# A change to a kernel

A Trainium2 kernel in Tile. Each change is traced through the code before it is run; then its result is given, and at the end why.

## The inputs

From the reference program:

~~~python
D_MODEL = 2048
BATCH = 1
SEQ = 256
DEPTH = 2
GRID_W = 64
HEAD_DIM = 128
NA_HEADS = D_MODEL // HEAD_DIM
NA_WIN_ROWS = 8
NA_WIN_COLS = 16
DIL_GROUPS = ((128, 1), (512, 4), (2048, 16))
DIL_HEADS = 8
ROPE_THETA = 500000.0
ROPE_DIM = HEAD_DIM // 4
D_FF = 4 * D_MODEL
N_MIXERS = 2
BLOCK_Q = 128
EPS = 1e-6
NEG = -1e30
kernel_name = "hybrid_natten_dilated_encoder"
_drawn_inputs = setup_inputs
def setup_inputs(seed: int = 0) -> dict:
    key = jax.random.key(seed)
    ks = jax.random.split(key, 16)
    f32 = jnp.float32
    G = len(DIL_GROUPS)
    def w(k, shape, fan_in):
        return jax.random.normal(k, shape, f32) * (fan_in ** -0.5)
    def gain(k):
        return 1.0 + 0.02 * jax.random.normal(k, (D_MODEL,), f32)
    return {
        "x": jax.random.normal(ks[0], (BATCH, SEQ, D_MODEL), f32),
        "na_norm": gain(ks[1]),
        "na_wqkv": w(ks[2], (D_MODEL, 3 * NA_HEADS * HEAD_DIM), D_MODEL),
        "na_rpb": 0.1 * jax.random.normal(ks[3], (NA_HEADS, 2 * NA_WIN_ROWS - 1, 2 * NA_WIN_COLS - 1), f32),
        "na_wo": w(ks[4], (NA_HEADS * HEAD_DIM, D_MODEL), NA_HEADS * HEAD_DIM),
        "ffn0_norm": gain(ks[5]),
        "ffn0_w1": w(ks[6], (D_MODEL, D_FF), D_MODEL),
        "ffn0_w2": w(ks[7], (D_FF, D_MODEL), D_FF),
        "dil_norm": gain(ks[8]),
        "dil_wqkv": w(ks[9], (D_MODEL, G * 3 * DIL_HEADS * HEAD_DIM), D_MODEL),
        "dil_wo": w(ks[10], (DIL_HEADS * HEAD_DIM, D_MODEL), DIL_HEADS * HEAD_DIM),
        "ffn1_norm": gain(ks[11]),
        "ffn1_w1": w(ks[12], (D_MODEL, D_FF), D_MODEL),
        "ffn1_w2": w(ks[13], (D_FF, D_MODEL), D_FF),
        "final_norm": gain(ks[14]),
    }
def setup_inputs(seed=0):
    import zlib
    import numpy as np
    out = dict(_drawn_inputs(seed))
    spreads = {}
    factors = {'na_norm': 7.214,
     'na_rpb': 2.717,
     'ffn0_norm': 2.935,
     'dil_norm': 8.0,
     'ffn1_norm': 12.824,
     'final_norm': 7.816}
    for name, (base, spread) in spreads.items():
        noise = np.random.default_rng([zlib.crc32(name.encode()), seed]).standard_normal(out[name].shape)
        drawn = base * np.exp(spread * noise) if base else spread * noise
        out[name] = __import__('jax').numpy.asarray(drawn.astype(out[name].dtype))
    for name, factor in factors.items():
        out[name] = (out[name] * factor).astype(out[name].dtype)
    return out
~~~

## The kernel

This version passes the check below.

~~~python
from contextlib import ExitStack
import concourse.bass as bass
import concourse.tile as tile
from concourse import mybir
from concourse.masks import make_identity
from concourse._compat import with_exitstack
F32 = mybir.dt.float32
F32R = mybir.dt.float32r
AF = mybir.ActivationFunctionType
ALU = mybir.AluOpType
AX = mybir.AxisListType
P = 128
T = 256
D = 2048
KT = D // P
NB = D // 512
HD = 128
DFF = 8192
EPS = 1e-6
SCALE = HD ** -0.5
GRID_W = 64
ROWS = T // GRID_W
RPB = 15 * 31
class Step:
    def __init__(self, src, quarters):
        self.src = src
        self.quarters = quarters
        self.evac = []
        self.tasks = [[] for _ in range(4)]
        self.post = []
@with_exitstack
def tile_encoder(ctx: ExitStack, tc: tile.TileContext, ins, out):
    nc = tc.nc
    const = ctx.enter_context(tc.tile_pool(name="const", bufs=1))
    wpool = ctx.enter_context(tc.tile_pool(name="wpool", bufs=3))
    hlpool = ctx.enter_context(tc.tile_pool(name="hlpool", bufs=4))
    big = ctx.enter_context(tc.tile_pool(name="big", bufs=9))
    mid = ctx.enter_context(tc.tile_pool(name="mid", bufs=9))
    tmp = ctx.enter_context(tc.tile_pool(name="tmp", bufs=2))
    small = ctx.enter_context(tc.tile_pool(name="small", bufs=4))
    ps_acc = ctx.enter_context(tc.tile_pool(name="ps_acc", bufs=3, space=bass.MemoryType.PSUM))
    ps_misc = ctx.enter_context(tc.tile_pool(name="ps_misc", bufs=2, space=bass.MemoryType.PSUM))
    ctx.enter_context(tc.manual_schedule())
    x = const.tile([P, 2, D], F32, name="x")
    ident = const.tile([P, P], F32, name="ident")
    make_identity(nc, ident)
    gT = const.tile([P, 4, KT], F32, name="gT")
    namask = const.tile([P, GRID_W], F32, name="namask")
    rope_c = const.tile([32, T], F32, name="rope_c")
    rope_s = const.tile([32, T], F32, name="rope_s")
    x_in = ins["x"].rearrange("(t p) d -> p t d", p=P)
    steps = []
    def load(i):
        if i >= len(steps):
            return
        s = steps[i]
        s.w = wpool.tile([P, 4, 512], F32, name="w", tag="w")
        s.hi, s.lo = [None] * 2, [None] * 2
        if i == 0:
            for u in range(2):
                nc.sync.dma_start(s.w[:, 2 * u:2 * u + 2, :], s.src[:, 2 * u:2 * u + 2, :])
        else:
            nc.sync.dma_start(s.w, s.src)
    def prep(i, u):
        if i >= len(steps):
            return
        s = steps[i]
        hi = hlpool.tile([P, 2, 512], F32R, name="wh", tag="wh")
        lo = hlpool.tile([P, 2, 512], F32R, name="wl", tag="wl")
        part = s.w[:, 2 * u:2 * u + 2, :]
        nc.scalar.copy(hi, part)
        nc.vector.tensor_tensor(out=lo, in0=part, in1=hi.bitcast(F32), op=ALU.subtract)
        s.hi[u], s.lo[u] = hi, lo
    def block(w, k, c):
        return w[4 * k * P:4 * (k + 1) * P, c:c + 512].rearrange("(a p) n -> p a n", p=P)
    def split(dst_hi, dst_lo, src):
        nc.scalar.copy(dst_hi, src)
        nc.vector.tensor_tensor(out=dst_lo, in0=src, in1=dst_hi.bitcast(F32), op=ALU.subtract)
    def gemm_cols(w, col, xT, nk, done):
        acc = {}
        made = []
        for k in range(nk):
            def quarter(s, n, k=k):
                if k == 0:
                    if n % 2 == 0:
                        acc[n // 2] = ps_acc.tile([P, 2, 512], F32, name="acc", tag="acc")
                    js, parts = range(n // 2 * 2, n // 2 * 2 + 2), range(n % 2 * 2, n % 2 * 2 + 2)
                else:
                    js, parts = range(4), (n,)
                for j in js:
                    o = acc[j // 2][:, j % 2, :]
                    cs = slice(j * P, (j + 1) * P)
                    for a in parts:
                        xt = xT[k][:, a]
                        first = k == 0 and a == 0
                        last = k == nk - 1 and a == 3
                        nc.tensor.matmul(o, s.hi[a // 2][:, a % 2, cs], xt.rearrange("p h t -> p (h t)"),
                                         start=first, stop=False)
                        nc.tensor.matmul(o[:, :T], s.lo[a // 2][:, a % 2, cs], xt[:, 0, :],
                                         start=False, stop=last)
            s = Step(block(w, k, col), quarter)
            steps.append(s)
            made.append(s)
        for j in range(2):
            def ev(j=j):
                b = tmp.tile([P, 2, T], F32, name="b", tag="b", bufs=2)
                nc.scalar.copy(b, acc[j][:, :, T:])
                z = tmp.tile([P, 2, T], F32, name="z", tag="z", bufs=2)
                nc.vector.tensor_tensor(out=z, in0=acc[j][:, :, :T], in1=b, op=ALU.add)
                acc[("z", j)] = z
            made[-1].evac.append(ev)
        made[-1].post.append(lambda: done([acc[("z", j)] for j in range(2)]))
        return made
    def gemm_rows(w, col, xT, ks, acc, first_k, last_k):
        made = []
        for k in ks:
            def quarter(s, a, k=k):
                if k == first_k and a == 0:
                    acc[0] = ps_acc.tile([P, 2, 512], F32, name="acc", tag="acc")
                for tb in range(2):
                    o = acc[0][:, tb, :]
                    ts_ = slice(tb * P, (tb + 1) * P)
                    xh, xl = xT[k][:, a, 0, ts_], xT[k][:, a, 1, ts_]
                    wh, wl = s.hi[a // 2][:, a % 2, :], s.lo[a // 2][:, a % 2, :]
                    nc.tensor.matmul(o, xh, wh, start=(k == first_k and a == 0), stop=False)
                    nc.tensor.matmul(o, xh, wl, start=False, stop=False)
                    nc.tensor.matmul(o, xl, wh, start=False, stop=(k == last_k and a == 3))
            s = Step(block(w, k, col), quarter)
            steps.append(s)
            made.append(s)
        return made
    class Norm:
        def __init__(self, n, perm):
            self.n, self.perm = n, perm
            self.xT = [None] * NB
            self.ss = small.tile([P, 2, NB], F32, name="ss", tag="ss", bufs=2)
        def squares(self, c):
            for tb in range(2):
                junk = tmp.tile([P, 512], F32, name="junk", tag="p", bufs=5)
                nc.scalar.activation(junk, x[:, tb, c * 512:(c + 1) * 512], AF.Square,
                                     accum_out=self.ss[:, tb, c:c + 1])
        def transposes(self, c, half):
            self.tp = ps_misc.tile([P, 2, T], F32, name="misc", tag="misc")
            for a in range(2):
                kt = 4 * c + 2 * half + a
                for tb in range(2):
                    nc.tensor.transpose(self.tp[:, a, tb * P:(tb + 1) * P], x[:, tb, kt * P:(kt + 1) * P], ident)
        def parts(self, c, half):
            if half == 0:
                self.xT[c] = big.tile([P, 4, 2, T], F32R, name="xT", tag="big")
            xT = self.xT[c]
            for a in range(2 * half, 2 * half + 2):
                src = self.tp[:, a % 2, :]
                hi, lo = xT[:, a, 0, :], xT[:, a, 1, :]
                if self.perm:
                    src = src.rearrange("p (j s r) -> p r s j", s=4, r=4)
                    hi = hi.rearrange("p (r s j) -> p r s j", s=4, r=4)
                    lo = lo.rearrange("p (r s j) -> p r s j", s=4, r=4)
                g = gT[:, self.n, 4 * c + a:4 * c + a + 1]
                nc.scalar.activation(hi, src, AF.Copy, scale=g)
                if self.perm:
                    gx = tmp.tile([P, T], F32, name="gx", tag="p", bufs=5)
                    nc.vector.tensor_scalar(out=gx.rearrange("p (r s j) -> p r s j", s=4, r=4), in0=src,
                                            scalar1=g, scalar2=None, op0=ALU.mult)
                    nc.vector.tensor_tensor(out=xT[:, a, 1, :], in0=gx, in1=xT[:, a, 0, :].bitcast(F32),
                                            op=ALU.subtract)
                else:
                    nc.vector.scalar_tensor_tensor(out=lo, in0=src, scalar=g, in1=hi.bitcast(F32),
                                                   op0=ALU.mult, op1=ALU.subtract)
        def rstd(self):
            r = rsqrt_mean(self.ss)
            self.r = r
            self.rw = tmp.tile([P, 2, P], F32, name="rw", tag="p", bufs=5)
            nc.vector.tensor_copy(self.rw, r.unsqueeze(2).to_broadcast([P, 2, P]))
        def rows(self):
            self.bc_ps = ps_misc.tile([P, 2, T], F32, name="misc", tag="misc")
            for tb in range(2):
                nc.tensor.matmul(self.bc_ps[:, 0, tb * P:(tb + 1) * P], self.rw[:, tb, :], ident,
                                 start=True, stop=True)
        def rows_out(self):
            self.bc = small.tile([P, T], F32, name="rbc", tag="rbc", bufs=2)
            src, dst = self.bc_ps[:, 0, :], self.bc
            if self.perm:
                src = src.rearrange("p (j s r) -> p r s j", s=4, r=4)
                dst = dst.rearrange("p (r s j) -> p r s j", s=4, r=4)
            nc.vector.tensor_copy(dst, src)
        def cols(self):
            self.r_ps = ps_misc.tile([P, 2, T], F32, name="misc", tag="misc")
            for tb in range(2):
                nc.tensor.matmul(self.r_ps[:, 0, 2 * tb:2 * tb + 2], self.bc[:, tb * P:(tb + 1) * P],
                                 ident[:, 0:2], start=True, stop=True)
        def cols_out(self):
            self.r = small.tile([P, 2], F32, name="rstd", tag="rstd", bufs=2)
            nc.vector.tensor_copy(self.r, self.r_ps[:, 0, 0:4].rearrange("p (t u) -> p t u", u=2)[:, :, 0])
    def rsqrt_mean(ss):
        a = small.tile([P, 2], F32, name="ms", tag="ms", bufs=2)
        nc.vector.tensor_reduce(out=a, in_=ss, op=ALU.add, axis=AX.X)
        nc.vector.tensor_scalar(out=a, in0=a, scalar1=1.0 / D, scalar2=EPS, op0=ALU.mult, op1=ALU.add)
        r = small.tile([P, 2], F32, name="rstd", tag="rstd", bufs=2)
        nc.scalar.sqrt(r, a)
        nc.vector.reciprocal(r, r)
        u = small.tile([P, 2], F32, name="ru", tag="ru", bufs=2)
        nc.vector.tensor_tensor(out=u, in0=r, in1=r, op=ALU.mult)
        nc.vector.tensor_tensor(out=u, in0=u, in1=a, op=ALU.mult)
        nc.vector.tensor_scalar(out=u, in0=u, scalar1=-0.5, scalar2=1.5, op0=ALU.mult, op1=ALU.add)
        nc.vector.tensor_tensor(out=r, in0=r, in1=u, op=ALU.mult)
        return r
    def add_rows(made, col_block, acc, norm, chunk_done):
        cs = slice(col_block * 512, (col_block + 1) * 512)
        for tb in range(2):
            made[-1].evac.append(lambda tb=tb: nc.vector.tensor_tensor(
                out=x[:, tb, cs], in0=x[:, tb, cs], in1=acc[0][:, tb, :], op=ALU.add))
        if norm is not None:
            made[-1].post.append(lambda: norm().squares(col_block))
        if chunk_done is not None:
            chunk_done(made[-1], col_block)
    later = []
    def at(i, pe=None, post=None, quarter=1):
        later.append((i, pe, post, quarter))
    def pending_norm(get):
        def chunk_done(step, c):
            i = steps.index(step)
            for half in range(2):
                at(i + 1, lambda half=half: get().transposes(c, half), lambda half=half: get().parts(c, half),
                   quarter=1 + half)
            if c == NB - 1:
                at(i, None, lambda: get().rstd())
                at(i + 2, lambda: get().rows(), lambda: get().rows_out())
                if get().perm:
                    at(i + 3, lambda: get().cols(), lambda: get().cols_out())
        return chunk_done
    norms = [Norm(0, False), None, None, None]
    n0 = norms[0]
    na_oT = [None] * 4
    rpb = ins["rpb"]
    class NaHeads:
        def __init__(self, c):
            self.c = c
        def load_bias(self, h):
            if h == 0:
                self.bias = big.tile([P, 4, 6, GRID_W], F32, name="bias", tag="big")
            for e in range(2):
                nc.sync.dma_start(self.bias[e * GRID_W:(e + 1) * GRID_W, h],
                                  bass.AP(rpb.tensor, (self.c * 4 + h) * RPB + (5 - e) * 31 - 48,
                                          [[1, GRID_W], [31, 6], [1, GRID_W]]))
        def mask_bias(self):
            v = self.bias.rearrange("p h o c -> p (h o) c")
            nc.vector.tensor_tensor(out=v, in0=v, in1=namask.unsqueeze(1).to_broadcast([P, 24, GRID_W]),
                                    op=ALU.add)
        def qk(self, which):
            t = mid.tile([P, 4, T], F32, name="qk", tag="mid")
            setattr(self, which, t)
            scale = SCALE if which == "q" else 1.0
            def done(zs):
                for j, z in enumerate(zs):
                    nc.vector.scalar_tensor_tensor(
                        out=t[:, 2 * j:2 * j + 2, :], in0=z, scalar=scale,
                        in1=n0.bc.unsqueeze(1).to_broadcast([P, 2, T]), op0=ALU.mult, op1=ALU.mult)
            return done
        def v_out(self, acc):
            self.v = mid.tile([P, 2, 512], F32, name="v", tag="mid")
            for tb in range(2):
                nc.scalar.activation(self.v[:, tb, :], acc[0][:, tb, :], AF.Copy, scale=n0.r[:, tb:tb + 1])
        def s1_pe(self, h):
            s = ps_misc.tile([P, 2, T], F32, name="misc", tag="misc")
            self.s = s
            for tb in range(2):
                nc.tensor.matmul(s[:, tb, :], self.q[:, h, tb * P:(tb + 1) * P], self.k[:, h, :],
                                 start=True, stop=True)
        def s1_post(self, h):
            p = tmp.tile([P, 2, T], F32, name="p", tag="p", bufs=5)
            for tb in range(2):
                nc.vector.tensor_tensor(out=p[:, tb, :].rearrange("p (r c) -> p r c", c=GRID_W),
                                        in0=self.s[:, tb, :].rearrange("p (r c) -> p r c", c=GRID_W),
                                        in1=self.bias[:, h, 2 - 2 * tb:6 - 2 * tb, ::-1], op=ALU.add)
            softmax(p)
            setattr(self, f"p{h}", p)
        def s2_pe(self, h):
            pt = ps_misc.tile([P, 2, T], F32, name="misc", tag="misc")
            self.pt = pt
            p = getattr(self, f"p{h}")
            for kt in range(2):
                for tb in range(2):
                    nc.tensor.transpose(pt[:, kt, tb * P:(tb + 1) * P], p[:, tb, kt * P:(kt + 1) * P], ident)
        def s2_post(self, h):
            t = tmp.tile([P, 2, T], F32, name="pT", tag="p", bufs=5)
            nc.scalar.copy(t, self.pt)
            setattr(self, f"pT{h}", t)
        def s3_pe(self, h):
            o = ps_misc.tile([P, 2, T], F32, name="misc", tag="misc")
            self.o = o
            pT = getattr(self, f"pT{h}")
            for kt in range(2):
                nc.tensor.matmul(o[:, 0, :], self.v[:, kt, h * P:(h + 1) * P], pT[:, kt, :],
                                 start=(kt == 0), stop=(kt == 1))
        def s3_post(self, h):
            if na_oT[self.c] is None:
                na_oT[self.c] = big.tile([P, 4, 2, T], F32R, name="oT", tag="big")
            t = na_oT[self.c]
            split(t[:, h, 0, :], t[:, h, 1, :], self.o[:, 0, :])
    def softmax(p):
        m = small.tile([P, 2], F32, name="m", tag="m")
        nc.vector.tensor_reduce(out=m, in_=p, op=ALU.max, axis=AX.X, negate=True)
        z = small.tile([P, 2], F32, name="sum", tag="sum")
        for tb in range(2):
            nc.scalar.activation(p[:, tb, :], p[:, tb, :], AF.Exp, bias=m[:, tb:tb + 1],
                                 accum_out=z[:, tb:tb + 1])
        nc.vector.reciprocal(z, z)
        for tb in range(2):
            nc.vector.tensor_scalar(out=p[:, tb, :], in0=p[:, tb, :], scalar1=z[:, tb:tb + 1], scalar2=None,
                                    op0=ALU.mult)
    wqkv = ins["na_wqkv"]
    NA_TASKS = ("s1", 0), ("s1", 1), ("s2", 0), ("s1", 2), ("s3", 0), ("s2", 1), ("s1", 3), ("s3", 1), \
        ("s2", 2), ("s3", 2), ("s2", 3), ("s3", 3)
    for c in range(4):
        H = NaHeads(c)
        H.done = {}
        for n, which in enumerate("qk"):
            made = gemm_cols(wqkv, n * D + c * 512, n0.xT, 4, lambda zs, H=H, which=which: H.done[which](zs))
            made[-1].evac.insert(0, lambda H=H, which=which: H.done.__setitem__(which, H.qk(which)))
        i = steps.index(made[0])
        for h in range(4):
            at(i + h, None, lambda H=H, h=h: H.load_bias(h))
        acc = {}
        made = gemm_rows(wqkv, 2 * D + c * 512, n0.xT, range(4), acc, 0, 3)
        made[-1].evac.append(lambda H=H, acc=acc: H.v_out(acc))
        i = steps.index(made[0])
        at(i, None, H.mask_bias)
        for n, (task, h) in enumerate(NA_TASKS):
            at(i + 1 + n, lambda H=H, h=h, task=task: getattr(H, task + "_pe")(h),
               lambda H=H, h=h, task=task: getattr(H, task + "_post")(h))
    def out_rows(w, xT, nk, norm, chunk_done, order=None):
        accs = [{} for _ in range(NB)]
        order = order or [(c, k) for c in range(NB) for k in range(nk)]
        for c, k in order:
            made = gemm_rows(w, c * 512, xT, [k], accs[c], 0, nk - 1)
            if k == nk - 1:
                add_rows(made, c, accs[c], norm, chunk_done)
        return made
    def begin_norm(n, perm):
        norms[n] = Norm(n, perm)
        return pending_norm(lambda: norms[n])
    out_rows(ins["na_wo"], na_oT, 4, lambda: norms[1], begin_norm(1, False),
             [(c, k) for c in range(3) for k in range(3)] + [(c, 3) for c in range(3)] + [(3, k) for k in range(4)])
    def ffn(norm, w1, w2, next_norm, next_done):
        for g in range(4):
            hT = [None] * 4
            for c in range(4):
                def done(zs, c=c, hT=hT):
                    t = hT[c] = big.tile([P, 4, 2, T], F32R, name="hT", tag="big")
                    for z in zs:
                        nc.vector.scalar_tensor_tensor(
                            out=z, in0=z, scalar=0.0, in1=norm.bc.unsqueeze(1).to_broadcast([P, 2, T]),
                            op0=ALU.max, op1=ALU.mult)
                        nc.scalar.activation(z, z, AF.Square)
                    for j, z in enumerate(zs):
                        split(t[:, 2 * j:2 * j + 2, 0, :], t[:, 2 * j:2 * j + 2, 1, :], z)
                gemm_cols(w1, (4 * g + c) * 512, norm.xT, 4, done)
            w2g = w2[g * D:(g + 1) * D, :]
            last = g == 3
            out_rows(w2g, hT, 4, next_norm if last else None, next_done if last else None)
    ffn(norms[1], ins["ffn0_w1"], ins["ffn0_w2"], lambda: norms[2], begin_norm(2, True))
    n2 = norms[2]
    dil_oT = [None] * 2
    rope = {}
    def make_rope():
        dm = mid.tile([P, 2, 512], F32, name="dmask", tag="mid")
        nc.scalar.dma_start(dm, ins["dmask"].rearrange("p (t k) -> p t k", t=2))
        rope["mask"] = dm
        for which, scale in (("q", SCALE), ("k", 1.0)):
            a = tmp.tile([P, T], F32, name="ra", tag="ra" + which, bufs=1)
            b = tmp.tile([32, T], F32, name="rb", tag="rb" + which, bufs=1)
            nc.vector.tensor_scalar(out=a, in0=n2.bc, scalar1=scale, scalar2=None, op0=ALU.mult)
            nc.vector.tensor_tensor(out=b, in0=a[:32], in1=rope_s, op=ALU.mult)
            nc.vector.tensor_tensor(out=a[:32], in0=a[:32], in1=rope_c, op=ALU.mult)
            rope[which] = (a, b)
    SWAP = [(i + 16) % 32 for i in range(32)]
    class DilHeads:
        def __init__(self, hh):
            self.hh = hh
            self.q, self.k, self.v, self.sc = {}, {}, {}, {}
        def qk(self, which, g):
            t = mid.tile([P, 4, T], F32, name="qk", tag="mid")
            getattr(self, which)[g] = t
            def done(zs):
                a, b = rope[which]
                for j, z in enumerate(zs):
                    o = t[:, 2 * j:2 * j + 2, :]
                    nc.vector.tensor_tensor(out=o, in0=z, in1=a.unsqueeze(1).to_broadcast([P, 2, T]), op=ALU.mult)
                    sh = tmp.tile([32, 2, T], F32, name="sh", tag="p", bufs=5)
                    nc.vector.stream_shuffle(sh, z[:32], SWAP)
                    nc.vector.tensor_tensor(out=sh, in0=sh, in1=b.unsqueeze(1).to_broadcast([32, 2, T]),
                                            op=ALU.mult)
                    nc.vector.tensor_tensor(out=o[:32], in0=o[:32], in1=sh, op=ALU.add)
            return done
        def v_out(self, g, acc):
            t = mid.tile([P, 2, 512], F32, name="v", tag="mid")
            self.v[g] = t
            for tb in range(2):
                nc.scalar.activation(t[:, tb, :], acc[0][:, tb, :], AF.Copy, scale=n2.r[:, tb:tb + 1])
        def s1_pe(self, h, g):
            s = ps_misc.tile([P, 2, T], F32, name="misc", tag="misc")
            self.s = s
            n = T if g == 0 else P
            for tb in range(2):
                blk = slice(tb * P, (tb + 1) * P)
                keys = slice(0, T) if g == 0 else blk
                nc.tensor.matmul(s[:, tb, :n], self.q[g][:, h, blk], self.k[g][:, h, keys], start=True, stop=True)
        def s1_post(self, h, g):
            if h % 2 == 0 and g == 0:
                self.sc[h // 2] = big.tile([P, 2, 2, 512], F32, name="sc", tag="big")
            p = self.sc[h // 2][:, h % 2]
            ks = (slice(0, 256), slice(256, 384), slice(384, 512))[g]
            n = T if g == 0 else P
            nc.vector.tensor_tensor(out=p[:, :, ks], in0=self.s[:, :, :n], in1=rope["mask"][:, :, ks], op=ALU.add)
            if g == 2:
                softmax(p)
        def s2_pe(self, h):
            p = self.sc[h // 2][:, h % 2]
            self.pt = [ps_misc.tile([P, 2, T], F32, name="misc", tag="misc") for _ in range(2)]
            for tb in range(2):
                blk = slice(tb * P, (tb + 1) * P)
                for kt in range(2):
                    nc.tensor.transpose(self.pt[0][:, kt, blk], p[:, tb, kt * P:(kt + 1) * P], ident)
                for g in (1, 2):
                    nc.tensor.transpose(self.pt[1][:, g - 1, blk], p[:, tb, (g + 1) * P:(g + 2) * P], ident)
        def s2_post(self, h):
            t = mid.tile([P, 4, T], F32, name="dpT", tag="mid")
            for i in range(2):
                nc.scalar.copy(t[:, 2 * i:2 * i + 2, :], self.pt[i])
            setattr(self, f"pT{h}", t)
        def s3_pe(self, h):
            o = ps_misc.tile([P, 2, T], F32, name="misc", tag="misc")
            self.o = o
            pT = getattr(self, f"pT{h}")
            hs = slice(h * P, (h + 1) * P)
            for kt in range(2):
                nc.tensor.matmul(o[:, 0, :], self.v[0][:, kt, hs], pT[:, kt, :], start=(kt == 0), stop=False)
            for g in (1, 2):
                for tb in range(2):
                    blk = slice(tb * P, (tb + 1) * P)
                    nc.tensor.matmul(o[:, 0, blk], self.v[g][:, tb, hs], pT[:, g + 1, blk], start=False,
                                     stop=(g == 2 and tb == 1))
        def s3_post(self, h):
            if dil_oT[self.hh] is None:
                dil_oT[self.hh] = big.tile([P, 4, 2, T], F32R, name="oT", tag="big")
            t = dil_oT[self.hh]
            src = self.o[:, 0, :].rearrange("p (r s j) -> p j s r", r=4, s=4)
            hi = t[:, h, 0, :].rearrange("p (j s r) -> p j s r", r=4, s=4)
            lo = t[:, h, 1, :].rearrange("p (j s r) -> p j s r", r=4, s=4)
            nc.scalar.copy(hi, src)
            nc.vector.tensor_tensor(out=lo, in0=src, in1=hi.bitcast(F32), op=ALU.subtract)
    wd = ins["dil_wqkv"]
    at(len(steps) + 2, None, make_rope)
    for hh in range(2):
        H = DilHeads(hh)
        H.done = {}
        begins = []
        for g in range(3):
            for n, which in enumerate("qk"):
                made = gemm_cols(wd, g * 3072 + n * 1024 + hh * 512, n2.xT, 4,
                                 lambda zs, H=H, which=which, g=g: H.done[which, g](zs))
                made[-1].evac.insert(0, lambda H=H, which=which, g=g: H.done.__setitem__((which, g), H.qk(which, g)))
            begins.append(steps.index(made[-1]) + 1)
        for g in range(3):
            acc = {}
            made = gemm_rows(wd, g * 3072 + 2048 + hh * 512, n2.xT, range(4), acc, 0, 3)
            made[-1].evac.append(lambda H=H, g=g, acc=acc: H.v_out(g, acc))
        for g in range(3):
            for h in range(4):
                at(begins[g] + 1 + h, lambda H=H, h=h, g=g: H.s1_pe(h, g), lambda H=H, h=h, g=g: H.s1_post(h, g))
        for h in range(4):
            at(begins[2] + 6 + h, lambda H=H, h=h: H.s2_pe(h), lambda H=H, h=h: H.s2_post(h))
            at(begins[2] + 12 + h // 2, lambda H=H, h=h: H.s3_pe(h), lambda H=H, h=h: H.s3_post(h),
               quarter=(1, 3)[h % 2])
    out_rows(ins["dil_wo"], dil_oT, 2, lambda: norms[3], begin_norm(3, False),
             [(0, 0), (1, 0), (0, 1), (1, 1), (2, 0), (2, 1), (3, 0), (3, 1)])
    class Final:
        perm = False
        def __init__(self):
            self.ss = small.tile([P, 2, NB], F32, name="ss", tag="ss", bufs=2)
            self.g = None
        def load(self):
            self.g = big.tile([P, D], F32, name="gf", tag="big")
            nc.scalar.dma_start(self.g, ins["final_norm"].to_broadcast([P, D]))
        def squares(self, c):
            cs = slice(c * 512, (c + 1) * 512)
            Norm.squares(self, c)
            for tb in range(2):
                nc.vector.tensor_tensor(out=x[:, tb, cs], in0=x[:, tb, cs], in1=self.g[:, cs], op=ALU.mult)
        def finish(self):
            r = rsqrt_mean(self.ss)
            o_v = out.rearrange("(t p) d -> p t d", p=P)
            for tb in range(2):
                for half in range(2):
                    hs = slice(half * 1024, (half + 1) * 1024)
                    if half == 0:
                        nc.vector.tensor_scalar(out=x[:, tb, hs], in0=x[:, tb, hs], scalar1=r[:, tb:tb + 1],
                                                scalar2=None, op0=ALU.mult)
                    else:
                        nc.scalar.activation(x[:, tb, hs], x[:, tb, hs], AF.Copy, scale=r[:, tb:tb + 1])
                    nc.sync.dma_start(o_v[:, tb, hs], x[:, tb, hs])
    fin = Final()
    at(len(steps) + 100, None, fin.load)
    ffn(norms[3], ins["ffn1_w1"], ins["ffn1_w2"], lambda: fin, None)
    for i, pe, post, q in later:
        if pe is None:
            steps[i].post.append(post)
        else:
            steps[i].tasks[q].append((pe, post))
    def load_x(c):
        nc.sync.dma_start(x[:, :, c * 512:(c + 1) * 512], x_in[:, :, c * 512:(c + 1) * 512])
    nc.scalar.dma_start(gT, ins["gains"].rearrange("p (n k) -> p n k", k=KT))
    for c in range(3):
        load_x(c)
        load(c)
    load_x(3)
    nc.scalar.dma_start(namask, ins["namask"])
    nc.scalar.dma_start(rope_c, ins["rope_c"])
    nc.scalar.dma_start(rope_s, ins["rope_s"])
    for half in range(2):
        n0.transposes(0, half)
        n0.parts(0, half)
    prep(0, 0)
    prep(0, 1)
    load(3)
    prep(1, 0)
    prep(1, 1)
    load(4)
    for c in range(1, 4):
        for half in range(2):
            steps[c - 1].tasks[1 + half].insert(0, (lambda c=c, half=half: n0.transposes(c, half),
                                                lambda c=c, half=half: n0.parts(c, half)))
        steps[c - 1].post.append(lambda c=c: n0.squares(c - 1))
    steps[2].post.append(lambda: n0.squares(3))
    steps[2].post.append(n0.rstd)
    steps[3].tasks[2].append((n0.rows, n0.rows_out))
    for i, s in enumerate(steps):
        for n in range(4):
            s.quarters(s, n)
            for pe, post in s.tasks[n]:
                pe()
            if n == 1:
                prep(i + 2, 0)
            for pe, post in s.tasks[n]:
                post()
        for f in s.evac:
            f()
        prep(i + 2, 1)
        load(i + 5)
        for f in s.post:
            f()
        s.w = s.hi = s.lo = None
    fin.finish()
_WEIGHTS = ["na_wqkv", "na_wo", "ffn0_w1", "ffn0_w2", "dil_wqkv", "dil_wo", "ffn1_w1", "ffn1_w2"]
def _constants():
    import numpy as np
    c = np.arange(GRID_W)
    start = np.clip(c - 8, 0, GRID_W - 16)
    ok = (c[None, :] >= start[:, None]) & (c[None, :] < start[:, None] + 16)
    na = np.where(ok, 0.0, -1e30).astype(np.float32)[:, ::-1]
    na = np.ascontiguousarray(np.concatenate([na, na], axis=0))
    i = np.arange(T)
    tok = (i // 64) + 4 * ((i // 16) % 4) + 16 * (i % 16)
    dm = np.full((T, 512), -1e30, np.float32)
    dm[:, :256][np.abs(tok[:, None] - tok[None, :]) <= 64] = 0.0
    for tb in range(2):
        q = tok[tb * P:(tb + 1) * P]
        for n, dil in ((0, 4), (1, 16)):
            same = (q[:, None] % dil) == (q[None, :] % dil)
            dm[tb * P:(tb + 1) * P, 256 + n * P:256 + (n + 1) * P][same] = 0.0
    dm = np.ascontiguousarray(dm.reshape(2, P, 512).transpose(1, 0, 2).reshape(P, 1024))
    inv = np.float32(500000.0) ** (-np.arange(0, 32, 2, dtype=np.float32) / np.float32(32))
    ang = tok.astype(np.float32)[None, :] * inv.astype(np.float32)[:, None]
    cos, sin = np.cos(ang).astype(np.float32), np.sin(ang).astype(np.float32)
    return {
        "namask": na,
        "dmask": dm,
        "rope_c": np.ascontiguousarray(np.concatenate([cos, cos], axis=0)),
        "rope_s": np.ascontiguousarray(np.concatenate([-sin, sin], axis=0)),
    }
def kernel(**inputs):
    import numpy as np
    import concourse.bacc as bacc
    from concourse.bass_utils import run_bass_kernel_spmd
    data = {name: np.ascontiguousarray(inputs[name]) for name in _WEIGHTS}
    data["x"] = np.ascontiguousarray(inputs["x"]).reshape(T, D)
    gains = [np.asarray(inputs[n]).reshape(KT, P).T for n in ("na_norm", "ffn0_norm", "dil_norm", "ffn1_norm")]
    data["gains"] = np.ascontiguousarray(np.concatenate(gains, axis=1))
    data["final_norm"] = np.ascontiguousarray(inputs["final_norm"]).reshape(1, D)
    data["rpb"] = np.ascontiguousarray(np.asarray(inputs["na_rpb"])[:, :, ::-1]).reshape(16, RPB)
    data.update(_constants())
    nc = bacc.Bacc("TRN2", target_bir_lowering=False, num_devices=1)
    ins = {
        name: nc.dram_tensor(f"in_{name}_dram", a.shape, mybir.dt.from_np(a.dtype), kind="ExternalInput").ap()
        for name, a in data.items()
    }
    out = nc.dram_tensor("out_0_dram", (T, D), F32, kind="ExternalOutput").ap()
    with tile.TileContext(nc) as tc:
        tile_encoder(tc, ins, out)
    r = run_bass_kernel_spmd(nc, [{f"in_{name}_dram": a for name, a in data.items()}], core_ids=[0])
    return r.results[0]["out_0_dram"].reshape(1, T, D)
~~~

## The check

Each version is built for the chip and then run in the instruction-level simulator with its race detector on. The run must end, and the outputs must be finite and agree with the reference within bounds. A version can fail by a data race, a semaphore race, a deadlock, NaN or inf, wrong values, a read of memory that it has not written, or a refusal by the build. The simulator fills memory that was never written with NaN and refuses most reads of bytes that still belong to an earlier tile. Tile gives a tile its slot at its first write; tiles of one tag take their slots in the order in which the code first writes them, while other ready work may be reordered; a deadlock over slots is found when the kernel is built.

## Change 1, to the kernel above

~~~diff
--- before.py
+++ after.py
@@ -76,6 +76,10 @@
     def split(dst_hi, dst_lo, src):
         nc.scalar.copy(dst_hi, src)
         nc.vector.tensor_tensor(out=dst_lo, in0=src, in1=dst_hi.bitcast(F32), op=ALU.subtract)
+    def three(o, left, right, start, stop):
+        nc.tensor.matmul(o, left[0], right[0], start=start, stop=False)
+        nc.tensor.matmul(o, left[0], right[1], start=False, stop=False)
+        nc.tensor.matmul(o, left[1], right[0], start=False, stop=stop)
     def gemm_cols(w, col, xT, nk, done):
         acc = {}
         made = []
@@ -233,6 +237,14 @@
     n0 = norms[0]
     na_oT = [None] * 4
     rpb = ins["rpb"]
+    def split_v(acc, r):
+        hi = mid.tile([P, 2, 512], F32R, name="v", tag="mid")
+        lo = mid.tile([P, 2, 512], F32R, name="v", tag="mid")
+        for tb in range(2):
+            nc.scalar.activation(hi[:, tb, :], acc[0][:, tb, :], AF.Copy, scale=r[:, tb:tb + 1])
+            nc.vector.scalar_tensor_tensor(out=lo[:, tb, :], in0=acc[0][:, tb, :], scalar=r[:, tb:tb + 1],
+                                           in1=hi[:, tb, :].bitcast(F32), op0=ALU.mult, op1=ALU.subtract)
+        return hi, lo
     class NaHeads:
         def __init__(self, c):
             self.c = c
@@ -248,25 +260,25 @@
             nc.vector.tensor_tensor(out=v, in0=v, in1=namask.unsqueeze(1).to_broadcast([P, 24, GRID_W]),
                                     op=ALU.add)
         def qk(self, which):
-            t = mid.tile([P, 4, T], F32, name="qk", tag="mid")
+            t = [mid.tile([P, 4, T], F32R, name="qk", tag="mid") for _ in range(2)]
             setattr(self, which, t)
             scale = SCALE if which == "q" else 1.0
             def done(zs):
+                for z in zs:
+                    nc.vector.scalar_tensor_tensor(
+                        out=z, in0=z, scalar=scale, in1=n0.bc.unsqueeze(1).to_broadcast([P, 2, T]),
+                        op0=ALU.mult, op1=ALU.mult)
                 for j, z in enumerate(zs):
-                    nc.vector.scalar_tensor_tensor(
-                        out=t[:, 2 * j:2 * j + 2, :], in0=z, scalar=scale,
-                        in1=n0.bc.unsqueeze(1).to_broadcast([P, 2, T]), op0=ALU.mult, op1=ALU.mult)
+                    split(t[0][:, 2 * j:2 * j + 2, :], t[1][:, 2 * j:2 * j + 2, :], z)
             return done
         def v_out(self, acc):
-            self.v = mid.tile([P, 2, 512], F32, name="v", tag="mid")
-            for tb in range(2):
-                nc.scalar.activation(self.v[:, tb, :], acc[0][:, tb, :], AF.Copy, scale=n0.r[:, tb:tb + 1])
+            self.v = split_v(acc, n0.r)
         def s1_pe(self, h):
             s = ps_misc.tile([P, 2, T], F32, name="misc", tag="misc")
             self.s = s
             for tb in range(2):
-                nc.tensor.matmul(s[:, tb, :], self.q[:, h, tb * P:(tb + 1) * P], self.k[:, h, :],
-                                 start=True, stop=True)
+                three(s[:, tb, :], [q[:, h, tb * P:(tb + 1) * P] for q in self.q],
+                      [k[:, h, :] for k in self.k], True, True)
         def s1_post(self, h):
             p = tmp.tile([P, 2, T], F32, name="p", tag="p", bufs=5)
             for tb in range(2):
@@ -283,16 +295,16 @@
                 for tb in range(2):
                     nc.tensor.transpose(pt[:, kt, tb * P:(tb + 1) * P], p[:, tb, kt * P:(kt + 1) * P], ident)
         def s2_post(self, h):
-            t = tmp.tile([P, 2, T], F32, name="pT", tag="p", bufs=5)
-            nc.scalar.copy(t, self.pt)
+            t = [tmp.tile([P, 2, T], F32R, name="pT", tag="p", bufs=5) for _ in range(2)]
+            split(t[0], t[1], self.pt)
             setattr(self, f"pT{h}", t)
         def s3_pe(self, h):
             o = ps_misc.tile([P, 2, T], F32, name="misc", tag="misc")
             self.o = o
             pT = getattr(self, f"pT{h}")
             for kt in range(2):
-                nc.tensor.matmul(o[:, 0, :], self.v[:, kt, h * P:(h + 1) * P], pT[:, kt, :],
-                                 start=(kt == 0), stop=(kt == 1))
+                three(o[:, 0, :], [v[:, kt, h * P:(h + 1) * P] for v in self.v], [t[:, kt, :] for t in pT],
+                      kt == 0, kt == 1)
         def s3_post(self, h):
             if na_oT[self.c] is None:
                 na_oT[self.c] = big.tile([P, 4, 2, T], F32R, name="oT", tag="big")
@@ -380,20 +392,27 @@
             self.hh = hh
             self.q, self.k, self.v, self.sc = {}, {}, {}, {}
         def qk(self, which, g):
-            t = mid.tile([P, 4, T], F32, name="qk", tag="mid")
+            dt = F32R if g == 0 else F32
+            t = [mid.tile([P, 4, T], dt, name="qk", tag="mid") for _ in range(2 if g == 0 else 1)]
             getattr(self, which)[g] = t
             def done(zs):
                 a, b = rope[which]
                 for j, z in enumerate(zs):
-                    o = t[:, 2 * j:2 * j + 2, :]
-                    nc.vector.tensor_tensor(out=o, in0=z, in1=a.unsqueeze(1).to_broadcast([P, 2, T]), op=ALU.mult)
+                    js = slice(2 * j, 2 * j + 2)
+                    o = z if g == 0 else t[0][:, js, :]
                     sh = tmp.tile([32, 2, T], F32, name="sh", tag="p", bufs=5)
                     nc.vector.stream_shuffle(sh, z[:32], SWAP)
                     nc.vector.tensor_tensor(out=sh, in0=sh, in1=b.unsqueeze(1).to_broadcast([32, 2, T]),
                                             op=ALU.mult)
+                    nc.vector.tensor_tensor(out=o, in0=z, in1=a.unsqueeze(1).to_broadcast([P, 2, T]), op=ALU.mult)
                     nc.vector.tensor_tensor(out=o[:32], in0=o[:32], in1=sh, op=ALU.add)
+                    if g == 0:
+                        split(t[0][:, js, :], t[1][:, js, :], z)
             return done
         def v_out(self, g, acc):
+            if g == 0:
+                self.v[g] = split_v(acc, n2.r)
+                return
             t = mid.tile([P, 2, 512], F32, name="v", tag="mid")
             self.v[g] = t
             for tb in range(2):
@@ -405,7 +424,11 @@
             for tb in range(2):
                 blk = slice(tb * P, (tb + 1) * P)
                 keys = slice(0, T) if g == 0 else blk
-                nc.tensor.matmul(s[:, tb, :n], self.q[g][:, h, blk], self.k[g][:, h, keys], start=True, stop=True)
+                q, k = [t[:, h, blk] for t in self.q[g]], [t[:, h, keys] for t in self.k[g]]
+                if g == 0:
+                    three(s[:, tb, :], q, k, True, True)
+                else:
+                    nc.tensor.matmul(s[:, tb, :n], q[0], k[0], start=True, stop=True)
         def s1_post(self, h, g):
             if h % 2 == 0 and g == 0:
                 self.sc[h // 2] = big.tile([P, 2, 2, 512], F32, name="sc", tag="big")
@@ -425,21 +448,23 @@
                 for g in (1, 2):
                     nc.tensor.transpose(self.pt[1][:, g - 1, blk], p[:, tb, (g + 1) * P:(g + 2) * P], ident)
         def s2_post(self, h):
-            t = mid.tile([P, 4, T], F32, name="dpT", tag="mid")
-            for i in range(2):
-                nc.scalar.copy(t[:, 2 * i:2 * i + 2, :], self.pt[i])
-            setattr(self, f"pT{h}", t)
+            pT = mid.tile([P, 4, T], F32R, name="dpT", tag="mid")
+            hi, lo = pT[:, 0:2, :], pT[:, 2:4, :]
+            t = tmp.tile([P, 2, T], F32, name="dpTd", tag="p", bufs=5)
+            split(hi, lo, self.pt[0])
+            nc.scalar.copy(t, self.pt[1])
+            setattr(self, f"pT{h}", (hi, lo, t))
         def s3_pe(self, h):
             o = ps_misc.tile([P, 2, T], F32, name="misc", tag="misc")
             self.o = o
-            pT = getattr(self, f"pT{h}")
+            hi, lo, pT = getattr(self, f"pT{h}")
             hs = slice(h * P, (h + 1) * P)
             for kt in range(2):
-                nc.tensor.matmul(o[:, 0, :], self.v[0][:, kt, hs], pT[:, kt, :], start=(kt == 0), stop=False)
+                three(o[:, 0, :], [v[:, kt, hs] for v in self.v[0]], [hi[:, kt, :], lo[:, kt, :]], kt == 0, False)
             for g in (1, 2):
                 for tb in range(2):
                     blk = slice(tb * P, (tb + 1) * P)
-                    nc.tensor.matmul(o[:, 0, blk], self.v[g][:, tb, hs], pT[:, g + 1, blk], start=False,
+                    nc.tensor.matmul(o[:, 0, blk], self.v[g][:, tb, hs], pT[:, g - 1, blk], start=False,
                                      stop=(g == 2 and tb == 1))
         def s3_post(self, h):
             if dil_oT[self.hh] is None:
~~~

### Trace

1. Hunks in order.
- `three`: three matmuls (hi·hi, hi·lo, lo·hi) into one PSUM region.
- `split_v`: two F32R `[P,2,512]` tiles, tag `mid`, read `acc[0]` and `r`.
- `NaHeads.qk`: two `mid` tiles; `z` scaled in place, then split.
- `v_out`, `s1_pe`: use `split_v` and `three`; tag `misc`.
- `s2_post`, `s3_pe`: two tag `p` tiles per head; `three` over `kt`.
- `DilHeads.qk`: two `mid` tiles for g=0; `o = z`; the multiply moves after the shuffle.
- Dilated `v_out`, `s1_pe`: split path for g=0.
- Dilated `s2_post`, `s3_pe`: `dpT` holds hi/lo; new `p` tile `dpTd`; index `g + 1` becomes `g - 1`.

2. Space. Each `mid` tile is 4·256·4 or 2·512·4 = 4096 bytes, each new `p` tile 2·256·4 = 2048 bytes, the sizes the tags already had. `bufs` stays 9 and 5. SBUF and PSUM totals do not move; only the live counts do.

3. Tag `mid`, neighbourhood layer: can 9 slots run out? For chunk c, q (2) is first written in the post of step 12c+3, k (2) at 12c+7, v (2) in the evac of 12c+11. With i = 12c+8, task n runs at 12c+9+n. The last `s1` (n=6) is at 12c+15, the last `s3` (n=11) at 12c+20.
- c=0: step 11 holds 6. Step 15 reads q,k for the last time in quarter 1, and its post writes the next q: 8 even counting the old ones.
- Step 19: v0, q1, k1 = 6. Step 23: v0 was last read at 20, so 6.
- c=3 ends at step 56 with no new `mid` tile.
The peak is 8 of 9.

4. Tag `mid`, dilated layer. S is the first step for one `hh`; `begins` = S+8, S+16, S+24.
- S+2: `dm` (1). S+3: q0 pair (3). S+7: k0 pair (5). S+11: q1 (6). `s1_pe(3,0)` at S+12 frees four (2).
- S+15: k1 (3). S+19: q2 (4). S+20 frees q1,k1 (2). S+23: k2 (3).
- S+27: v0 pair (5). `s1_pe(3,2)` at S+28 frees q2,k2 (3).
- S+30: dpT0 (4). S+31: dpT1, then v1 (6). S+32: dpT2 (7). S+33: dpT3 (8). S+35: v2 (9).
Does anything ask for a tenth? `s3_pe` runs at S+36 (h=0,1) and S+37 (h=2,3); `s3_post` writes a `big` tile. The next `mid` write is q0 of hh=1 at S+39, after S+37 has read every v and dpT. For hh=1 the count is the same or lower, since `dm` is last read at its S+28. Nine tiles fill nine slots exactly, and each release depends only on instructions written earlier than the write that needs the slot.

5. Tag `p` (5 slots), neighbourhood layer, through `NA_TASKS`: s1 0 → p0 (1); s1 1 (2); s2 0 → p1 and pT0 pair (3, or 4 until the transposes of p0 finish); s1 2 (4); s3 0 (2); s2 1 (3); s1 3 (4); s3 1 (2); s2 2 (3); s3 2 (1); s2 3 (2); s3 3 (0). Other users: `junk` and `rw` of norm 0 are done by step 3, the first task is at 9. For c=3 the tasks span 45 to 56; the first `squares` of norm 1 follows block (0,3), step 48+9 = 57. One slot is always spare.

6. Tag `p`, dilated layer. `dpTd` is written at S+30..S+33 (4 live) and read at S+36, S+37. Steps S+24..S+35 are `gemm_rows` for v and take no `p` tile; `softmax` works in `sc`. The next `sh` is at S+39. After hh=1, `junk` first appears at order entry (0,1), step S+38. Peak 4 of 5.

7. PSUM accumulation in `s1_pe`. `s` is 2·256·4 = 2048 bytes, one bank. Does the tb=1 `start=True` damage tb=0? The Trainium skill, "PSUM — Partial Sum Buffer", states that a first matmul clears the written-bits of the whole bank but not the data, and that matmuls start and complete in program order. The three tb=0 matmuls come before tb=1 opens, and nothing adds to columns 0..255 afterwards. The two groups are never open together.

8. `s3_pe`. Neighbourhood: kt=0 opens with `start=True`, five matmuls add onto `o[:, 0, :]`, `stop` on the sixth. Dilated: six F32R matmuls cover all 256 columns and set their bits; four F32 matmuls with `start=False` add onto `blk` halves. On an accumulation group that mixes F32R and F32 inputs the Trainium skill does not say more than that accumulation is FP32 in PSUM; each single matmul has operands of one dtype: `self.v[0]` with hi/lo both F32R, `self.v[g]` with `dpTd` both F32.

9. Indices. `nc.scalar.copy(t, self.pt[1])` places `pt[1][:, g - 1, blk]` at `t[:, g - 1, blk]`; the reader takes `pT[:, g - 1, blk]`: g=1 → 0, g=2 → 1, in bounds. `hi[:, kt, :]` equals `pt[0][:, kt, :]`, fully written by four transposes (kt, tb ∈ {0,1}²). For g=1,2, `self.q[g]` is a one-item list and `q[0]` is the old operand.

10. In-place rope for g=0. With `o = z`, would the shuffle see scaled data? `stream_shuffle(sh, z[:32], SWAP)` is now written before `tensor_tensor(out=o, in0=z, ...)`, so it reads the raw `z`; Tile tracks that write-after-read on the tile. Then `o[:32] += sh` and `split(t[0][:, js, :], t[1][:, js, :], z)` for js = 0:2 and 2:4 writes all four heads. Both SBUF inputs of each VectorE op start at partition 0. The value equals the old formula.

11. Writers before readers. Neighbourhood q and k are written at 12c+3 and 12c+7, first read at 12c+9; v at 12c+11, first read at 12c+13. `n2.r` is evaluated at S+27, after `cols_out` at S+2. Tag `z` (2 slots) is last read in the post of its step and refilled four steps later.

12. Operands and banks. In `split_v` the VectorE op has one PSUM tensor input (`acc[0][:, tb, :]`), an SBUF pointer scalar and an SBUF `in1`, within the limit of one PSUM input. It reads `hi[:, tb, :]`, so it waits for the ScalarE op that read the same bank; the tb=1 activation uses the other bank of `acc`. In `split(..., self.pt)` the same dependence through `dst_hi` orders ScalarE before VectorE on the `misc` bank. All outputs go to SBUF at 4 bytes per element, and each matmul output is 256 columns, inside one bank.

13. Values. `three` omits only lo·lo, the product of two rounding residues, plus the rounding of lo itself. Scores of size near 7.2² ≈ 52 carry a second-order relative error, comparable to the error q and k already have from `gemm_cols`, which drops the same term. Masked probabilities are 0, giving hi = lo = 0 and no NaN.

14. Weighing. No step led to a fault. The tightest point is the write of v2 at S+35, the ninth live `mid` tile; it is closed by `mid = ...tile_pool(name="mid", bufs=9)` and by the absence of another `mid` write before S+39. The riskiest new access is the in-place `o = z`, closed by the shuffle line standing before the multiply. The remaining doubt is the mixed-dtype group of step 8. The version is expected to pass.

Verdict before the run: it passes the check (chance of passing: 87 in 100).

### Result

The version passed the check.

## Why change 1 passed

A near version deadlocked:

~~~text
DeadlockException: Deadlock detected!
Tile dpT_10549 (needed by I-10554, InstTensorCopy from kernel.py::455) is waiting for a slot of tag 'mid' of pool 'mid' (bufs=9); all of that tag's slots are held by dmask_9081, dpT_10445, dpT_10446, dpT_10495, dpT_10496, dpT_10550, v_10326, v_10327, v_10513.
Tile w_10571 (needed by I-10572, InstDMACopy from kernel.py::63) is waiting for a slot of tag 'w' (without tag= or offset=, a tile's tag is its name) of pool 'wpool' (bufs=3); all of that tag's slots are held by w_10417, w_10467, w_10520.
[cut]
~~~

From that version to this one:

~~~diff
--- before.py
+++ after.py
@@ -449,7 +449,7 @@
                     nc.tensor.transpose(self.pt[1][:, g - 1, blk], p[:, tb, (g + 1) * P:(g + 2) * P], ident)
         def s2_post(self, h):
-            t = mid.tile([P, 2, T], F32, name="dpT", tag="mid")
-            hi = mid.tile([P, 2, T], F32R, name="dpT", tag="mid")
-            lo = tmp.tile([P, 2, T], F32R, name="dpTl", tag="p", bufs=5)
+            pT = mid.tile([P, 4, T], F32R, name="dpT", tag="mid")
+            hi, lo = pT[:, 0:2, :], pT[:, 2:4, :]
+            t = tmp.tile([P, 2, T], F32, name="dpTd", tag="p", bufs=5)
             split(hi, lo, self.pt[0])
             nc.scalar.copy(t, self.pt[1])
~~~

The tightest place is tag `mid`, `bufs=9`, in the dilated layer, where probability and v tiles wait for `s3_pe` at `begins[2] + 12 + h // 2`. Here `pT = mid.tile([P, 4, T], F32R, ...)` packs hi and lo into one 4096-byte slot, and the F32 copy goes to `dpTd` in tag `p` (4 of 5 live). For hh=0 the live set at the write of `self.v[2]` is `dm`, two v0, four `dpT`, v1, v2: nine.

The near version took two `mid` tiles per head, `t` and `hi`. After heads 0 and 1 the tag held `dm`, the v0 pair, four `dpT` and v1: eight. Head 2's `hi` took the ninth, and `nc.scalar.copy(t, self.pt[1])` asked for a tenth. The message matches: `dpT_10549` waits while `dmask_9081`, five `dpT` and three `v` tiles hold the slots. The `dpT` and `v` tiles free only in `s3_pe`, which the code writes at S+36 and S+37, after this copy at S+32; `dmask` frees only after hh=1's `s1_post`. The `w_10571` wait likely follows from the stall.

The rule comes from the code's `bufs=9` and the message: live tiles of a tag cannot exceed its slots. Tile finds such a deadlock while building, so no program reaches a chip. Whether the group mixing F32R and F32 matmuls is sound on a chip: not run.

The trace in hindsight. Step 4 decided it; its count of nine at S+35 holds on recount, and the near version's holders are `dm`, the v0 pair, v1 and five `dpT`, with v2 not yet written.

Step 5 holds: at ("s1", 2) p1, the pT0 pair and p2 make 4, the peak is 4 of 5, and one slot stays spare. Step 14 holds: for hh=0 the next `mid` write after v2 is at S+39, and for hh=1 none follows. Two numbers are loose, both harmlessly. Step 12's "each matmul output is 256 columns" is false for the dilated g=1 and g=2 matmuls, which write 128 columns, still inside one bank. Step 11's "refilled four steps later" is only the shortest gap for tag `z`; after a neighbourhood k it is eight steps.

The pass settles step 8's mixed-dtype doubt for the builder and simulator only. Step 13's error bound was an estimate.

To carry over. When a precision split doubles the tiles that a pipeline stage takes from a tagged pool, count the tag's live tiles at each first write up to the last reader, long-lived masks included, against `bufs`.
